# A change to a kernel

A Trainium2 kernel in Tile. Each change is traced through the code before it is run; then its result is given, and at the end why.

## The inputs

From the reference program:

~~~python
D_MODEL = 1024
BATCH = 1
SEQ = 256
DEPTH = 1
MOBA_HEADS = 8
MOBA_HEAD_DIM = 64
MOBA_BLOCK = 256
MOBA_TOPK = 3
MOBA_Q_CHUNK = 64
DIFF_HEADS = 4
DIFF_HEAD_DIM = 64
ATTN_Q_BLOCK = 128
ROPE_THETA = 10000.0
N_GROUPS = 4
EXPERTS_PER_GROUP = 8
N_EXPERTS = N_GROUPS * EXPERTS_PER_GROUP
EXPERT_TOPK = 2
D_EXPERT = 512
NORM_EPS = 1e-6
NEG_INF = -1e30
MOBA_WIDTH = MOBA_HEADS * MOBA_HEAD_DIM
DIFF_QK_WIDTH = DIFF_HEADS * 2 * DIFF_HEAD_DIM
DIFF_V_WIDTH = DIFF_HEADS * 2 * DIFF_HEAD_DIM
_SEGMENTS = (MOBA_WIDTH, MOBA_WIDTH, MOBA_WIDTH, DIFF_QK_WIDTH, DIFF_QK_WIDTH, DIFF_V_WIDTH, D_MODEL, D_MODEL)
IN_WIDTH = sum(_SEGMENTS)
IN_SPLITS = tuple(int(s) for s in np.cumsum(_SEGMENTS)[:-1])
kernel_name = 'hybrid_moba_diffattn_hmoe_adaln'
_drawn_inputs = setup_inputs
def setup_inputs(seed: int = 0) -> dict:
    key = jax.random.key(seed)
    ks = jax.random.split(key, 24)
    D = D_MODEL
    def nrm(k, shape, scale):
        return jax.random.normal(k, shape, jnp.float32) * scale
    return {
        'x': nrm(ks[0], (BATCH, SEQ, D), 1.0),
        'c': nrm(ks[1], (BATCH, D), 1.0),
        'w_ada': nrm(ks[2], (DEPTH, D, 6 * D), 0.5 * D ** -0.5),
        'b_ada': nrm(ks[3], (DEPTH, 6 * D), 0.02),
        'norm1_g': 1.0 + nrm(ks[4], (DEPTH, D), 0.02),
        'w_in': nrm(ks[5], (DEPTH, D, IN_WIDTH), D ** -0.5),
        'lambda_q1': nrm(ks[6], (DEPTH, DIFF_HEAD_DIM), 0.1),
        'lambda_k1': nrm(ks[7], (DEPTH, DIFF_HEAD_DIM), 0.1),
        'lambda_q2': nrm(ks[8], (DEPTH, DIFF_HEAD_DIM), 0.1),
        'lambda_k2': nrm(ks[9], (DEPTH, DIFF_HEAD_DIM), 0.1),
        'diff_subln_g': 1.0 + nrm(ks[10], (DEPTH, 2 * DIFF_HEAD_DIM), 0.02),
        'w_proj_moba': nrm(ks[11], (DEPTH, MOBA_WIDTH, D), MOBA_WIDTH ** -0.5),
        'w_proj_diff': nrm(ks[12], (DEPTH, DIFF_V_WIDTH, D), DIFF_V_WIDTH ** -0.5),
        'w_out': nrm(ks[13], (DEPTH, D, D), D ** -0.5),
        'norm2_g': 1.0 + nrm(ks[14], (DEPTH, D), 0.02),
        'w_group': nrm(ks[15], (DEPTH, D, N_GROUPS), D ** -0.5),
        'b_group': nrm(ks[16], (DEPTH, N_GROUPS), 0.01),
        'w_expert': nrm(ks[17], (DEPTH, D, N_EXPERTS), D ** -0.5),
        'b_expert': nrm(ks[18], (DEPTH, N_EXPERTS), 0.01),
        'w_gate': nrm(ks[19], (DEPTH, N_EXPERTS, D, D_EXPERT), D ** -0.5),
        'w_up': nrm(ks[20], (DEPTH, N_EXPERTS, D, D_EXPERT), D ** -0.5),
        'w_down': nrm(ks[21], (DEPTH, N_EXPERTS, D_EXPERT, D), D_EXPERT ** -0.5),
        'final_g': 1.0 + nrm(ks[22], (D,), 0.02),
    }
def setup_inputs(seed=0):
    import zlib
    import numpy as np
    out = dict(_drawn_inputs(seed))
    spreads = {}
    factors = {'b_ada': 2.98,
     'norm1_g': 7.835,
     'lambda_q1': 64.0,
     'lambda_k1': 5.392,
     'lambda_q2': 4.232,
     'lambda_k2': 8.0,
     'diff_subln_g': 8.0,
     'norm2_g': 5.443,
     'b_group': 8.0,
     'b_expert': 8.0,
     'final_g': 8.065}
    for name, (base, spread) in spreads.items():
        noise = np.random.default_rng([zlib.crc32(name.encode()), seed]).standard_normal(out[name].shape)
        drawn = base * np.exp(spread * noise) if base else spread * noise
        out[name] = jnp.asarray(drawn.astype(out[name].dtype))
    for name, factor in factors.items():
        out[name] = (out[name] * factor).astype(out[name].dtype)
    return out
~~~

## The kernel

This version passes the check below. Parts that the changes do not touch are left out, as marked.

~~~python
from contextlib import ExitStack
import numpy as np
import concourse.bass as bass
import concourse.tile as tile
from concourse import mybir
from concourse.bass import ds
from concourse._compat import with_exitstack
F32 = mybir.dt.float32
F32R = mybir.dt.float32r
BF = mybir.dt.bfloat16
I32 = mybir.dt.int32
U32 = mybir.dt.uint32
AF = mybir.ActivationFunctionType
OP = mybir.AluOpType
AX = mybir.AxisListType
PSUM = bass.MemoryType.PSUM
D = 1024
S = 256
KC = 8
NE = 32
FE = 512
EPS = 1e-6
NEG = -1e30
LAM_INIT = 0.8 - 0.6 * 1.0
SLOT = 8192
NSLOT = 26.75
NOV = 15
OV_AT = NE - 3
FGP = 512
VE_SPLITS = range(0, 12, 2)
ROPE_GP = ()
XTRA = 3
UNITS = ((4, (4,)), (3, (5,)), (5, (8, 9)), (6, (6,)), (7, (7,)), (8, (10,)), (9, (11,)))
DMA_SCRATCH = 1024
PLACES = {"x": 25, "xH": 24, "xL": 23, "xn": 22, "xT": 21, "hT": 20, "wsp0": 14, "cpad": 26,
# ... lines 36 to 41 left out
def constants():
    inv = (np.float32(1.0) / (np.float32(10000.0) ** (np.arange(0, 64, 2, dtype=np.float32) / np.float32(64)))).astype(np.float32)
    ang = np.arange(S, dtype=np.float32)[:, None] * inv[None, :]
    cos = np.cos(ang).astype(np.float32)
    sin = np.sin(ang).astype(np.float32)
    c = np.concatenate([cos, cos, -sin, sin], axis=1)
    return np.ascontiguousarray(c.reshape(2, 128, 2, 64).transpose(1, 0, 2, 3))
class Arena:
    def __init__(self, nc, size):
        self.nc = nc
        self.base = (nc.sbuf_base + 31) // 32 * 32
        nc.alloc_sbuf_tensor("arena", [128, self.base - nc.sbuf_base + size], mybir.dt.uint8)
        self.free = [(0, size)]
        self.n = 0
    def at(self, off, shape, dt, name):
        self.n += 1
        cols = int(np.prod(shape))
        t = self.nc.alloc_sbuf_tensor_at(f"{name}_{self.n}", [128, cols], dt, offset=self.base + off).ap()
        if len(shape) > 1:
            names = "abcde"[:len(shape)]
            t = t.rearrange(f"p ({' '.join(names)}) -> p {' '.join(names)}", **dict(zip(names[1:], shape[1:])))
        return t
    def get(self, size, high=False):
        best = None
        for i, (o, n) in enumerate(self.free):
            if n >= size and (best is None or high and n <= self.free[best][1]):
                best = i
        if best is None:
# ... lines 70 to 77 left out
    def take(self, off, size):
        (o, n), = [f for f in self.free if f[0] <= off and off + size <= f[0] + f[1]]
        self.free.remove((o, n))
        self.free.extend(f for f in ((o, off - o), (off + size, o + n - off - size)) if f[1])
        self.free.sort()
        return off, size
    def put(self, r):
        self.free.append(r)
        self.free.sort()
        out = []
        for o, n in self.free:
            if out and out[-1][0] + out[-1][1] == o:
                out[-1] = (out[-1][0], out[-1][1] + n)
            else:
                out.append((o, n))
        self.free = out
@with_exitstack
def tile_block(ctx: ExitStack, tc: tile.TileContext, d, out):
    nc = tc.nc
    sp, ve, sc, te, gp = nc.sync, nc.vector, nc.scalar, nc.tensor, nc.gpsimd
    ctx.enter_context(tc.manual_schedule(engines={mybir.EngineType.SP}))
    ar = Arena(nc, int(NSLOT * SLOT))
    cp = ctx.enter_context(tc.tile_pool(name="cp", bufs=1))
    small = ctx.enter_context(tc.tile_pool(name="small", bufs=2))
    psw = ctx.enter_context(tc.tile_pool(name="psw", bufs=4, space=PSUM))
    acc_es = ExitStack()
    psa = acc_es.enter_context(tc.tile_pool(name="psa", bufs=4, space=PSUM))
    def wk(name):
        return psw.tile([128, 512], F32, tag="wk", name=name)
    def v3(ap, k):
        return ap.rearrange("p (k n) -> p k n", k=k)
    def kp(ap):
        return ap.rearrange("(k p) n -> p k n", p=128)
    held = {}
    def room(name, size):
        if name not in held:
            held[name] = ar.take(int(PLACES[name] * SLOT), size) if name in PLACES else ar.get(size, True)
            assert held[name] is not None, (name, ar.free)
    def big(name, shape, dt=F32):
        room(name, 4 * int(np.prod(shape)))
        return ar.at(held[name][0], shape, dt, name)
    wanted = []
    def want(name, size):
        wanted.append((name, size))
    def drop(name):
        ar.put(held.pop(name))
    def cut(name, size):
        o, n = held[name]
        held[name] = (o, n - size)
        ar.put((o + n - size, size))
    class Turn:
        def __init__(self, name, size, bufs):
            self.name, self.size, self.bufs, self.i = name, size, bufs, 0
            room(name, size * bufs)
        def new(self, shape, dt=F32, name=None):
            off = held[self.name][0] + self.size * (self.i % self.bufs)
            self.i += 1
            return ar.at(off, shape, dt, name or self.name)
    WIDTHS = (256, 256, 256, 256)
    LAST = tuple((sum(WIDTHS[:i]), w) for i, w in enumerate(WIDTHS))
    order = []
    def both(kind, *units):
        for n in units:
            order.extend((kind, n, h) for h in range(2))
# ... lines 142 to 159 left out
    def feed():
        while wanted:
            name, size = wanted[0]
            r = ar.get(size, True)
            if r is None:
                return
            held[name] = r
            wanted.pop(0)
        while state["i"] < len(order) and (state["i"] == 0 or order[state["i"] - 1] != state["end"]):
            u = order[state["i"]]
            kind, n, h = u
            shape = [4, 512]
            if kind == "gu":
                shape = [2, 2, 512]
            elif kind == "adc":
                shape = [8, 256]
            elif kind == "winq":
                shape = [2, 512]
            elif kind == "dn":
                shape = [2, 1024] if n < NE - 1 else [4, LAST[h][1]]
            r = ar.get(4 * int(np.prod(shape)))
            if r is None:
                return
            t = ar.at(r[0], shape, F32, kind)
            rows, cols = slice(512 * h, 512 * h + 512), slice(512 * n, 512 * n + 512)
            if kind == "gu":
                rows = slice(256 * h, 256 * h + 256)
                sp.dma_start(t[:, 0], kp(d["w_gate"][0, n, rows, :]))
                sp.dma_start(t[:, 1], kp(d["w_up"][0, n, rows, :]))
            elif kind == "adc":
                c = D * n + 256 * h
                sp.dma_start(t, kp(d["w_ada"][0, :, c:c + 256]))
            elif kind == "winq":
                sp.dma_start(t, kp(d["w_in"][0, 256 * h:256 * h + 256, cols]))
            elif kind == "dn" and n < NE - 1:
                sp.dma_start(t, kp(d["w_down"][0, n, 256 * h:256 * h + 256, :]))
            elif kind == "dn":
                c, w = LAST[h]
                sp.dma_start(t, kp(d["w_down"][0, n, :, c:c + w]))
            else:
                src = {"ada": "w_ada", "win": "w_in", "wpm": "w_proj_moba", "wpd": "w_proj_diff", "wo": "w_out"}[kind]
                sp.dma_start(t, kp(d[src][0, rows, cols]))
            held[u] = r
            got[u] = t
            state["i"] += 1
            if extras and state["i"] > XTRA:
                extras.pop(0)()
            if u == state["end"]:
                return
    def upto(u):
        state["end"] = u
        feed()
    def done(u):
        del got[u]
        drop(u)
    crow = cp.tile([KC, 128], F32, name="crow")
    vrow, wrow = big("vrow", [128])[0:R_N], big("wrow", [128])[0:R_M]
    gp.memset(wrow, 0.0)
    def row_load(eng, dst, n):
        eng.dma_start(dst, d[n].rearrange("(k p) -> k p" if n == "final_g" else "o (k p) -> (o k) p", p=128))
# ... lines 220 to 240 left out
    io128 = cp.tile([128, 128], F32, name="io128")
    gp.iota(io128, pattern=[[1, 128]], base=0, channel_multiplier=0, allow_small_or_imprecise_dtypes=True)
    pix = cp.tile([128, 1], F32, name="pix")
    gp.iota(pix, pattern=[[1, 1]], base=0, channel_multiplier=1, allow_small_or_imprecise_dtypes=True)
    ident = cp.tile([128, 128], F32, name="ident")
    ve.tensor_scalar(ident, io128, pix, None, op0=OP.is_equal)
    ones = cp.tile([128, 128], F32, name="ones")
    ve.memset(ones, 1.0)
    nhalf = cp.tile([128, 1], F32, name="nhalf")
    ve.memset(nhalf, -0.5)
    cpad = big("cpad", [KC, 32])
    ccol = cp.tile([128, KC], F32, name="ccol")
    gp.memset(cpad, 0.0)
    oneb = cp.tile([128, 128], BF, name="oneb")
    gp.memset(oneb, 1.0)
    def warm(n, ps):
        for _ in range(n):
            te.matmul(ps, oneb, oneb[:, None, :].to_broadcast([128, 4, 128]), start=True, stop=True,
                      skip_group_check=True)
    def rstd(ss, n, name):
        w = ss.shape[-1]
        m = small.tile([128, 8], F32, tag="r_m", bufs=3, name=name + "m")[:, :w]
        y = small.tile([128, 8], F32, tag="r_y", bufs=4, name=name + "y")[:, :w]
        u = small.tile([128, 8], F32, tag="r_u", bufs=3, name=name + "u")[:, :w]
# ... lines 265 to 274 left out
    vec = cp.tile([128, R_N], F32, name="vec")
    gb1 = cp.tile([128, 2, KC], F32, name="gb1")
    def columns(rows, n, name):
        p = wk(name)
        te.transpose(p[:, :n], rows, ident[:n, :n])
        return p[:, :n]
    def scale_base(i, g, b):
        ve.scalar_tensor_tensor(gb1[:, i, :], vec[:, b:b + 8], 1.0, g, op0=OP.add, op1=OP.mult)
    modT = cp.tile([128, 5, KC], F32, name="modT")
    parts = {}
    turns["part"] = Turn("part", 2048, 2)
    def ada_part(part, w, k0):
        for j in range(w.shape[1]):
            k = k0 + j
            if k == 0:
                ve.tensor_scalar(part, w[:, j, :], ccol[:, k:k + 1], None, op0=OP.mult)
            else:
                ve.scalar_tensor_tensor(part, w[:, j, :], ccol[:, k:k + 1], part, op0=OP.mult, op1=OP.add)
    def ada_first(q):
        p = wk(f"adc{q}")
        part = parts["first"] = turns["part"].new([2, 256])
        for i, n in enumerate((1, 0)):
            w = got[("adc", n, q)]
            o = p[:, 256 * i:256 * i + 256]
            if q and i == 0:
                ada_part(part[:, 0, :], w, 0)
            else:
# ... lines 302 to 305 left out
    def ada_first_sum(q):
        part, r = parts["first"], wk(f"adq{q}")
        k = slice(2 * q, 2 * q + 2)
        for i in range(2):
            for j in range(2):
                te.matmul(r[:, 2 * i + j:2 * i + j + 1], part[:, i, 128 * j:128 * j + 128], ones[:, 0:1], start=True,
                          stop=True)
        ve.tensor_tensor(modT[:, 0, k], r[:, 0:2], vec[:, R_N1 + 2 * q:R_N1 + 2 * q + 2], op=OP.mult)
        ve.tensor_tensor(modT[:, 0, k], modT[:, 0, k], gb1[:, 0, k], op=OP.add)
        ve.tensor_tensor(modT[:, 1, k], r[:, 2:4], vec[:, R_B + 2 * q:R_B + 2 * q + 2], op=OP.add)
    def ada_ve(u):
        parts[u] = turns["part"].new([512])
        for h in range(2):
            ada_part(parts[u], got[("ada", u, h)], 4 * h)
            done(("ada", u, h))
            feed()
# ... lines 322 to 341 left out
    def rows_of(q, i, k0, n, width=128):
        for k in range(n):
            te.matmul(q[:, 128 * k:128 * k + 128], modT[:, i, k0 + k:k0 + k + 1].to_broadcast([128, width]), ident,
                      start=True, stop=True, skip_group_check=True)
    manual = ExitStack()
    manual.enter_context(tc.manual_schedule(engines={mybir.EngineType.PE}))
    ss1 = cp.tile([128, 2], F32, name="ss1")
    wps = wk("warm")
    warm(12, wps)
    sc.activation(ccol, columns(crow, KC, "crow"), AF.Silu)
    sc.activation(cpad[:, :, 0], ccol, AF.Copy)
# ... lines 353 to 368 left out
    def make_h(k0):
        for k in range(k0, k0 + 2):
            ve.tensor_scalar(hT[:, k, :], xT[:, k, :], modT[:, 0, k:k + 1], modT[:, 1, k:k + 1],
                             op0=OP.mult, op1=OP.add)
            sc.activation(xH[:, k, :], hT[:, k, :], AF.Copy)
            ve.tensor_sub(xL[:, k, :], hT[:, k, :], xH[:, k, :].bitcast(F32))
    nsplit = [0]
    def split(w, k0, n, name):
        t = turns["wsp"].new([2, n, 512], F32R, name)
        wh, wl = t[:, 0], t[:, 1]
        sc.activation(wh, w[:, k0:k0 + n, :], AF.Copy)
        eng = ve if nsplit[0] in VE_SPLITS else gp
        nsplit[0] += 1
        eng.tensor_sub(wl, w[:, k0:k0 + n, :], wh.bitcast(F32))
        return wh, wl
    def piece(acc, chunk, lh, ll, k0, last, ts=(0, 1)):
        wh, wl = chunk
        n = wh.shape[1]
        for k in range(n):
            for t in ts:
                s = slice(128 * t, 128 * t + 128)
                te.matmul(acc[t], lh[:, k0 + k, s], wh[:, k, :], start=k0 + k == 0, stop=False)
                te.matmul(acc[t], ll[:, k0 + k, s], wh[:, k, :], start=False, stop=False)
                te.matmul(acc[t], lh[:, k0 + k, s], wl[:, k, :], start=False, stop=last and k == n - 1)
    def half(acc, u, lh, ll, h, last, tail=False):
        w = got[u]
        chunks = []
        for c in range(4):
            chunks.append(split(w, c, 1, f"{u[0]}{u[1]}{u[2]}{c}"))
            if not tail:
                piece(acc, chunks[c], lh, ll, 4 * h + c, last and c == 3)
        for t in range(2) if tail else ():
            for c in range(4):
                piece(acc, chunks[c], lh, ll, 4 * h + c, last and c == 3, (t,))
        done(u)
        feed()
    def accs(name):
        return [psa.tile([128, 512], F32, tag="acc", name=f"{name}_{t}") for t in range(2)]
    def product(units, lh, ll, name, tail=False):
        acc = accs(name)
        for h, u in enumerate(units):
            last = h == len(units) - 1
            if last and tail:
                turns["wsp"].bufs, turns["wsp"].i = 4, 0
                cut("wsp", held["wsp"][1] - 2 * SLOT)
            half(acc, u, lh, ll, h, last, tail and last)
        return acc
    def in_proj(u):
        return product([("win", u, 0), ("win", u, 1)], xH, xL, f"in{u}")
    ada_first(0)
    ada_first_sum(0)
    acck, accq, accv = accs("ink"), accs("inq"), [wk(f"inv{t}") for t in range(2)]
    warm(4, acck[0])
    make_h(0)
    upto(("winq", 2, 3))
# ... lines 424 to 469 left out
    wge = cp.tile([128, KC, 40], F32, name="wge")
    bge = cp.tile([1, 40], F32, name="bge")
# ... lines 472 to 476 left out
    wec = cp.tile([128, R_M], F32, name="wec")
    ve.tensor_copy(wec, columns(wrow, R_M, "wec_ps"))
    scale_base(1, wec[:, R_N2:R_N2 + 8], R_B + 32)
    gsub = cp.tile([128, 1], F32, name="gsub")
    ve.tensor_scalar(gsub, wec[:, R_SUB:R_SUB + 1], 1.0 - LAM_INIT, None, op0=OP.mult)
    lpr = cp.tile([64, 2], F32, name="lpr")
# ... lines 483 to 485 left out
    nlam = cp.tile([128, 4], F32, name="nlam")
# ... lines 487 to 490 left out
    TQ = ((0, slice(0, 128), slice(0, 128)), (1, slice(128, 384), slice(0, 256)))
    def softmax(qk, c, nm):
# ... lines 493 to 499 left out
        for r in range(2):
            p = p_t.new([384])
            m = small.tile([128, 4], F32, tag="sm", bufs=6, name=f"m{nm}{c}{r}")
# ... lines 503 to 510 left out
    def transpose_p(p, nm):
        q = wk(f"pt{nm}")
        for i in range(3):
            te.transpose(q[:, 128 * i:128 * i + 128], p[:, 128 * i:128 * i + 128], ident)
        pt = pt_t.new([384])
        sc.activation(pt, q[:, 0:384], AF.Copy)
        return pt
# ... lines 518 to 520 left out
            for t, cols, keys in TQ:
                ve.tensor_scalar(p[:, cols], p[:, cols], m[:, 2 + t:3 + t], None, op0=OP.mult)
            pts.append(transpose_p(p, f"m{c}{r}"))
        o = wk(f"om{c}")
        for kt in range(2):
            for r in range(2):
                hd = 2 * c + r
                te.matmul(o[64 * r:64 * r + 64, 128 * kt:256], vm[:, kt, 64 * hd:64 * hd + 64],
                          pts[r][:, 256 * kt:256 + 128 * kt], start=kt == 0, stop=kt == 1)
        sc.activation(omf[:, c, :], o[:, 0:256], AF.Copy)
    qkd = ar.at(held["qk"][0], [2, 4, S], F32, "qkd")
    def adas(u):
        for a in dict(UNITS)[u]:
            ada_ve(a)
            ada_sum(a)
    rope(in_proj(4), qkd[:, 1], "kd")
    adas(4)
    rope(in_proj(3), qkd[:, 0], "qd", -0.125)
    adas(3)
    vd_ = ar.at(held["v"][0], [2, 512], F32, "vd")
    acc = in_proj(5)
    for t in range(2):
        sc.activation(vd_[:, t, :], acc[t], AF.Copy)
    adas(5)
    ods = ar.at(held["rope"][0], [2, 512], F32, "ods")
    od = [wk(f"od{t}") for t in range(2)]
    for h in range(4):
        (p1, m1), (p2, m2) = softmax(qkd, h, "d")
        ve.tensor_scalar(m2[:, 2:4], m2[:, 2:4], nlam, None, op0=OP.mult)
        for t, cols, keys in TQ:
            ve.tensor_scalar(p1[:, cols], p1[:, cols], m1[:, 2 + t:3 + t], None, op0=OP.mult)
            ve.scalar_tensor_tensor(p1[:, cols], p2[:, cols], m2[:, 2 + t:3 + t], p1[:, cols], op0=OP.mult, op1=OP.add)
        pt = transpose_p(p1, f"d{h}")
        vs = slice(128 * h, 128 * h + 128)
        te.matmul(od[0][:, vs], pt[:, 0:128], vd_[:, 0, vs], start=True, stop=True)
        te.matmul(od[1][:, vs], pt[:, 128:256], vd_[:, 0, vs], start=True, stop=False)
        te.matmul(od[1][:, vs], pt[:, 256:384], vd_[:, 1, vs], start=False, stop=True)
    for n in ("wrow", "brow", "cs", "mask", "p", "pt"):
        drop(n)
    sig = [big("sig0", [2, D])]
    feed()
    def gate(u):
        acc = in_proj(u)
        i, n = (u - 6) // 2, (u - 6) % 2
        for t in range(2):
            sc.activation(sig[i][:, t, 512 * n:512 * n + 512], acc[t], AF.Sigmoid)
    gate(6)
    adas(6)
    sd = small.tile([128, 8], F32, tag="sd", name="sd")
    for t in range(2):
        for h in range(4):
            vs = slice(128 * h, 128 * h + 128)
            sc.activation(ods[:, t, vs], od[t][:, vs], AF.Square, accum_out=sd[:, 4 * t + h:4 * t + h + 1])
    rsd = rstd(sd, 128, "rsd")
    omd = ar.at(held["qk"][0], [2, 4, S], F32R, "omd")
    for t in range(2):
        for h in range(4):
            vs = slice(128 * h, 128 * h + 128)
            ve.tensor_scalar(ods[:, t, vs], od[t][:, vs], rsd[:, 4 * t + h:4 * t + h + 1], None, op0=OP.mult)
        p = wk(f"odt{t}")
        for h in range(4):
            te.transpose(p[:, 128 * h:128 * h + 128], ods[:, t, 128 * h:128 * h + 128], ident)
        ts = slice(128 * t, 128 * t + 128)
        sc.activation(omd[:, 0, :, ts], v3(p, 4), AF.Copy, scale=gsub)
        ve.scalar_tensor_tensor(omd[:, 1, :, ts], v3(p, 4), gsub, omd[:, 0, :, ts].bitcast(F32),
                                op0=OP.mult, op1=OP.subtract)
    for n in ("part", "v", "rope"):
        drop(n)
    sig.append(big("sig1", [2, D]))
    omh = big("omh", [4, S], F32R)
    turns["part"] = Turn("part1", 2048, 1)
    feed()
    for u in (7, 8, 9):
        gate(u)
        adas(u)
    oml = ar.at(held["omf"][0], [4, S], F32R, "oml")
    sc.activation(omh, omf, AF.Copy)
    gp.tensor_sub(oml, omf, omh.bitcast(F32))
    drop("part1")
    drop("xH")
    drop("xL")
    mH, mL = big("mH", [KC, S], F32R), big("mL", [KC, S], F32R)
    feed()
    for n in range(2):
        y = [product([(kind, n, 0)], h, l, f"{kind}{n}")
             for kind, h, l in (("wpm", omh, oml), ("wpd", omd[:, 0], omd[:, 1]))]
        cols = slice(512 * n, 512 * n + 512)
        for t in range(2):
            for b in range(2):
                ve.tensor_tensor(sig[b][:, t, cols], sig[b][:, t, cols], y[b][t], op=OP.mult)
            ve.tensor_tensor(sig[0][:, t, cols], sig[0][:, t, cols], sig[1][:, t, cols], op=OP.add)
            p = wk(f"mt{n}{t}")
            for i in range(4):
                te.transpose(p[:, 128 * i:128 * i + 128], sig[0][:, t, 512 * n + 128 * i:512 * n + 128 * i + 128],
                             ident)
            ts = slice(128 * t, 128 * t + 128)
            sc.activation(mH[:, 4 * n:4 * n + 4, ts], v3(p, 4), AF.Copy)
            ve.tensor_sub(mL[:, 4 * n:4 * n + 4, ts], v3(p, 4), mH[:, 4 * n:4 * n + 4, ts].bitcast(F32))
    for n in ("sig0", "sig1", "omf", "omh", "qk"):
        drop(n)
    x2T = big("x2T", [4, S])
    feed()
    ve.tensor_scalar(modT[:, 2, :], modT[:, 2, :], -0.5, None, op0=OP.mult)
    iom = cp.tile([128, NE], F32, name="iom")
    gp.iota(iom, pattern=[[1, NE]], base=0, channel_multiplier=0, allow_small_or_imprecise_dtypes=True)
    gof = cp.tile([128, 4, 8], F32, name="gof")
    gp.iota(gof, pattern=[[1, 4], [0, 8]], base=0, channel_multiplier=0, allow_small_or_imprecise_dtypes=True)
    slots = cp.tile([128, 4, 32], F32, name="slots")
    gp.iota(slots, pattern=[[512, 4], [1, 32]], base=0, channel_multiplier=0, allow_small_or_imprecise_dtypes=True)
    slots = slots.rearrange("p a b -> p (a b)")
    e512 = cp.tile([1, NE], BF, name="e512")
    ve.tensor_scalar(e512, iom[0:1, :], 512.0, None, op0=OP.mult)
    trib = cp.tile([128, 128], BF, name="trib")
    ve.tensor_scalar(trib, io128, pix, None, op0=OP.is_gt)
    cb_ps = wk("cb_ps")
    for k in range(KC):
        te.matmul(cb_ps[0:1, 0:40], modT[:, 3, k:k + 1], wge[:, k, :], start=k == 0, stop=k == KC - 1)
    ve.tensor_tensor(bge, cb_ps[0:1, 0:40], bge, op=OP.add)
    for k in range(KC):
        ve.tensor_scalar(wge[:, k, :], wge[:, k, :], modT[:, 2, k:k + 1], None, op0=OP.mult)
    te.matmul(cb_ps[:, 64:104], ones[0:1, :], bge, start=True, stop=True)
    cb = cp.tile([128, 40], F32, name="cb")
    ve.tensor_copy(cb, cb_ps[:, 64:104])
    def rt(shape, name, dt=F32):
        return cp.tile([128] + shape, dt, name=name, bufs=1)
    ss2, ms2, m2 = rt([2, 2], "ss2"), rt([2], "ms2"), rt([2], "m2")
    lp = [wk(f"lg{t}") for t in range(2)]
    for n in range(2):
        acc = product([("wo", n, 0), ("wo", n, 1)], mH, mL, f"wo{n}", tail=n == 1)
        cols = slice(512 * n, 512 * n + 512)
        for t in range(2):
            ts = slice(128 * t, 128 * t + 128)
            ve.tensor_tensor(acc[t], acc[t], g1b[n], op=OP.mult)
            ve.tensor_tensor(x_sb[:, t, cols], x_sb[:, t, cols], acc[t], op=OP.add)
            p = wk(f"x2t{t}{n}")
            for i in range(4):
                te.transpose(p[:, 128 * i:128 * i + 128], x_sb[:, t, 512 * n + 128 * i:512 * n + 128 * i + 128], ident)
            sc.activation(acc[t], x_sb[:, t, cols], AF.Square, accum_out=ss2[:, t, n:n + 1])
            if (n, t) == (1, 1):
                ve.tensor_copy(x2T[:, :, ts], v3(p, 4))
            else:
                sc.activation(x2T[:, :, ts], v3(p, 4), AF.Copy)
            for k in range(4 * n, 4 * n + 4):
                te.matmul(lp[t][:, 0:40], x2T[:, k - 4 * n, ts], wge[:, k, :], start=k == 0, stop=k == KC - 1)
            if n == 0:
                ve.tensor_scalar(ms2[:, t:t + 1], ss2[:, t, 0:1], 1.0 / D, EPS, op0=OP.mult, op1=OP.add)
        drop(f"g1b{n}")
    acc_es.close()
    for n in ("mH", "mL", "wsp", "x2T"):
        drop(n)
    lg = rt([2, 40], "lg")
    mt = rt([2, NE], "mt", BF)
    idx = rt([2, 2], "idx")
    v8 = rt([2, 8], "v8")
    g8 = rt([2, 8], "g8")
    rs2 = rt([2, 1], "rs2")
    ms = rt([2, 2], "ms")
    pj = rt([NE], "pj")
    pos_ps = wk("pos_ps")
    pos = pos_ps[:, 0:2 * NE].rearrange("p (t n) -> p t n", t=2)
    for t in range(2):
        m, u = m2[:, t:t + 1], rt([2], f"u2{t}")
        r = rs2[:, t, :]
        ve.scalar_tensor_tensor(m, ss2[:, t, 1:2], 1.0 / D, ms2[:, t:t + 1], op0=OP.mult, op1=OP.add)
        gp.tensor_tensor(u[:, 0:1], m, nhalf, op=OP.pow)
        ve.scalar_tensor_tensor(u[:, 1:2], u[:, 0:1], m, u[:, 0:1], op0=OP.mult, op1=OP.mult)
        ve.scalar_tensor_tensor(r, u[:, 1:2], -3.0, u[:, 0:1], op0=OP.add, op1=OP.mult)
        ve.scalar_tensor_tensor(lg[:, t, :], lp[t][:, 0:40], r, cb, op0=OP.mult, op1=OP.add)
        gi = rt([8], f"gi{t}", U32)
        gf = rt([1], f"gf{t}")
        ve.max(g8[:, t, :], lg[:, t, 0:8])
        ve.max_index(gi, g8[:, t, :], lg[:, t, 0:8])
        ve.tensor_copy(gf, gi[:, 0:1])
        me = rt([NE], f"me{t}")
        ve.tensor_scalar(me, gof.rearrange("p a b -> p (a b)"), gf, NEG, op0=OP.not_equal, op1=OP.mult)
        ve.tensor_tensor(me, me, lg[:, t, 8:40], op=OP.add)
        ei = rt([8], f"ei{t}", U32)
        ve.max(v8[:, t, :], me)
        ve.max_index(ei, v8[:, t, :], me)
        ve.tensor_copy(idx[:, t, :], ei[:, 0:2])
        oh = rt([NE], f"oh{t}")
        ve.tensor_scalar(oh, iom, idx[:, t, 0:1], None, op0=OP.is_equal)
        ve.scalar_tensor_tensor(mt[:, t, :], iom, idx[:, t, 1:2], oh, op0=OP.is_equal, op1=OP.add)
        te.matmul(pos[:, t, :], oneb[0:1, :], e512, start=True, stop=False)
        if t == 1:
            te.matmul(pos[:, t, :], oneb, mt[:, 0, :], start=False, stop=False)
        te.matmul(pos[:, t, :], trib, mt[:, t, :], start=False, stop=True)
        for i in range(2):
            ve.scalar_tensor_tensor(pj, iom, idx[:, t, i:i + 1], pos[:, t, :],
                                    op0=OP.is_equal, op1=OP.mult, accum_out=ms[:, t, i:i + 1])
    psy = ctx.enter_context(tc.tile_pool(name="psy", bufs=1, space=PSUM, reuse_waits="tile"))
    y = psy.tile([128, 2, D], F32, name="y")
    class Batch:
        def __init__(self, base, piece, mb=None, width=128):
            self.base, self.width = base, width
            o = held[piece][0]
            for n, shape in (("t1", [2, width]), ("pr", [2, width]), ("tw", [2, width]), ("xe", [KC, width])):
                setattr(self, n, ar.at(o, shape, F32, n))
                o += 4 * int(np.prod(shape))
            self.outs = piece + "o"
            self.mb = ms if mb is None else mb
            if base and mb is None:
                self.mb = small.tile([128, 2, 2], F32, tag="mb", name=f"mb{base}")
                ve.tensor_scalar(self.mb, ms, -16.0 * base, None, op0=OP.add)
        def out_piece(self):
            o = held[self.outs][0]
            self.pt, self.dq = ar.at(o, [S], F32, "pt"), ar.at(o + 4 * S, [D], F32, "dq")
        def one_hots(self, s):
            for t in range(2):
                ve.tensor_scalar(self.t1[:, t, s], slots[:, s], self.mb[:, t, 0:1], None, op0=OP.is_equal)
                ve.scalar_tensor_tensor(self.pr[:, t, s], slots[:, s], self.mb[:, t, 1:2], self.t1[:, t, s],
                                        op0=OP.is_equal, op1=OP.add)
                ve.tensor_scalar(self.pr[:, t, s], self.pr[:, t, s], rs2[:, t, :], None, op0=OP.mult)
        def gather(self, s):
            w = s.stop - s.start
            self.one_hots(s)
            for g in range(2):
                p = wk(f"xe{self.base}{s.start}{g}")
                for i in range(4):
                    k = 4 * g + i
                    for t in range(2):
                        te.matmul(p[:, w * i:w * i + w], x_sb[:, t, 128 * k:128 * k + 128], self.pr[:, t, s],
                                  start=t == 0, stop=t == 1)
                for i in range(4):
                    k = 4 * g + i
                    ve.tensor_scalar(self.xe[:, k, s], p[:, w * i:w * i + w], modT[:, 2, k:k + 1], modT[:, 3, k:k + 1],
                                     op0=OP.mult, op1=OP.add)
        def gather_first(self):
            s = slice(0, 32)
            self.one_hots(s)
            p = wk(f"xr{self.base}")
            for t in range(2):
                for j in range(4):
                    te.matmul(p[32 * j:32 * j + 32, 0:256], self.pr[:, t, s], x_sb[:, t, 256 * j:256 * j + 256],
                              start=t == 0, stop=t == 1)
            r = self.tw.rearrange("p t n -> p (t n)")
            sc.activation(r, p[:, 0:256], AF.Copy)
            q = wk(f"xs{self.base}")
            for h in range(2):
                te.transpose(q[:, 128 * h:128 * h + 128], r[:, 128 * h:128 * h + 128], ident)
            src = q[:, 0:256].rearrange("p (h j s) -> p h j s", h=2, j=4)
            xe = self.xe[:, :, s].rearrange("p (j h) s -> p h j s", h=2)
            sc2, sh2 = (modT[:, i, :].rearrange("p (j h) -> p h j", h=2)[:, :, :, None].to_broadcast([128, 2, 4, 32])
                        for i in (2, 3))
            ve.tensor_tensor(xe, src, sc2, op=OP.mult)
            ve.tensor_tensor(xe, xe, sh2, op=OP.add)
        def weights(self):
            w = self.width
            for t in range(2):
                ve.tensor_scalar(self.tw[:, t, :], slots[:, 0:w], self.mb[:, t, 1:2], wts[:, t, 1:2], op0=OP.is_equal,
                                 op1=OP.mult)
                ve.scalar_tensor_tensor(self.tw[:, t, :], self.t1[:, t, :], wts[:, t, 0:1], self.tw[:, t, :],
                                        op0=OP.mult, op1=OP.add)
            p = wk(f"pt{self.base}")
            for t in range(2):
                te.transpose(p[0:w, 128 * t:128 * t + 128], self.tw[:, t, :], ident)
            sc.activation(self.pt[0:w, :], p[0:w, 0:256], AF.Copy)
        def combine(self, rows, last=False):
            for t in range(2):
                for n in range(2):
                    te.matmul(y[:, t, 512 * n:512 * n + 512], self.pt[rows, 128 * t:128 * t + 128],
                              self.dq[rows, 512 * n:512 * n + 512], start=False, stop=last, skip_group_check=True)
    BATCH, OUTS = 7 * 1024, 5 * 1024
    want("batch0", BATCH)
    feed()
    cur = Batch(0, "batch0")
    hid_t = Turn("hid", 512, 2)
    hq_t = Turn("hq", 512, 2)
    feed()
    cur.gather_first()
    g2g = [None]
    def swiglu(gu, nm):
        hid = hid_t.new([128])
        sc.activation(hid, gu[:, 0:128], AF.Silu)
        ve.tensor_tensor(hid, hid, gu[:, 128:256], op=OP.mult)
        tp = wk(f"tp{nm}")
        te.transpose(tp[:, 0:128], hid, ident)
        hq = hq_t.new([128])
        sc.activation(hq, tp[:, 0:128], AF.Copy)
        return hq
    def up(gu, xe, w, first, last):
        for j in range(4):
            te.matmul(gu[32 * j:32 * j + 32, 0:256], xe, w[:, :, 128 * j:128 * j + 128], start=first, stop=last)
    def down(dn, hq, w, k):
        for j in range(4):
            te.matmul(dn[32 * j:32 * j + 32, 0:256], hq[:, 32 * k:32 * k + 32], w[:, 256 * j:256 * j + 256],
                      start=k == 0, stop=k == 3)
    def scale_g2(dq, s, dn):
        for j in range(4):
            r = slice(32 * j, 32 * j + 32)
            ve.tensor_tensor(dq[s, 256 * j:256 * j + 256], dn[r, 0:256], g2g[0][r, :], op=OP.mult)
    def hidden(e, b):
        s = slice(32 * (e % 4), 32 * (e % 4) + 32)
        gu = wk(f"gu{e}")
        for q in range(4):
            w = got[("gu", e, q)]
            for k in range(2):
                up(gu, b.xe[:, 2 * q + k, s], w[:, :, k, :], (q, k) == (0, 0), (q, k) == (3, 1))
            done(("gu", e, q))
            feed()
            if e == NE - 1:
                warm(3, y[:, 0, 0:512])
        return swiglu(gu, e)
    def outputs(e, b, hq):
        if e == 0:
            g2g[0] = big("g2g", [256])
            q = wk("g2g")
            for j in range(4):
                rows_of(q[32 * j:32 * j + 32], 4, 2 * j, 2, 32)
            ve.tensor_copy(g2g[0], q[:, 0:256])
        dn = wk(f"dn{e}")
        for i in range(2):
            w = got[("dn", e, i)]
            if (e, i) == (0, 0):
                want(b.outs, OUTS)
            for k in range(2):
                down(dn, hq, w[:, k, :], 2 * i + k)
            done(("dn", e, i))
            feed()
            if e == NE - 2:
                warm((4, 2)[i], y[:, 0, 0:512])
        if e == 0:
            b.out_piece()
        scale_g2(b.dq, slice(32 * (e % 4), 32 * (e % 4) + 32), dn)
    def last_outputs(hq, b):
        e = NE - 1
        tail = len(LAST) - 1
        m3, ss3 = rt([2], "m3"), rt([2, tail + 2], "ss3")
        ve.memset(ss3[:, :, tail + 1], EPS * D)
        with tc.manual_schedule(engines={mybir.EngineType.PE, mybir.EngineType.DVE, mybir.EngineType.Activation}):
            def first(i):
                c, n = LAST[i]
                n //= 4
                dn = wk(f"dn{e}{i}")
                w = got[("dn", e, i)]
                for k in range(4):
                    for j in range(4):
                        te.matmul(dn[32 * j:32 * j + 32, 0:n], hq[:, 32 * k:32 * k + 32], w[:, k, n * j:n * j + n],
                                  start=k == 0, stop=k == 3)
                for j in range(4):
                    r = slice(32 * j, 32 * j + 32)
                    ve.tensor_tensor(b.dq[96:128, c + n * j:c + n * j + n], dn[r, 0:n], g2p[r, c // 4:c // 4 + n],
                                     op=OP.mult)
            first(0)
            for i, (c, n) in enumerate(LAST):
                cols = slice(c, c + n)
                if i < tail:
                    first(i + 1)
                if i == 0:
                    warm(0, y[:, 0, 0:512])
                z = wk(f"z{i}")
                for t in range(2):
                    te.matmul(z[:, n * t:n * t + n], b.pt[:, 128 * t:128 * t + 128], b.dq[:, cols], start=True, stop=True)
                ve.tensor_tensor(fo[:, :, cols], v3(z[:, 0:2 * n], 2), ysb[:, :, cols], op=OP.add)
                sc.activation(junk[:, 0:n], fo[:, 0, cols], AF.Square, accum_out=ss3[:, 0, i:i + 1])
                if i < tail - 1:
                    sc.activation(junk[:, 0:n], fo[:, 1, cols], AF.Square, accum_out=ss3[:, 1, i:i + 1])
                else:
                    ve.scalar_tensor_tensor(junk2[:, 0:n], fo[:, 1, cols], 1.0, fo[:, 1, cols], op0=OP.mult,
                                            op1=OP.mult, accum_out=ss3[:, 1, i:i + 1])
                if c < FGP:
                    gp.tensor_tensor(fo[:, :, cols], fo[:, :, cols], fg[:, None, cols].to_broadcast([128, 2, n]),
                                     op=OP.mult)
            ve.tensor_reduce(m3, ss3, axis=AX.X, op=OP.add)
            q3, u3, r3 = rt([2], "q3"), rt([2], "u3"), rt([2], "r3")
            gp.tensor_tensor(q3, m3, nhalf.to_broadcast([128, 2]), op=OP.pow)
            for t in range(2):
                ve.scalar_tensor_tensor(u3[:, t:t + 1], q3[:, t:t + 1], m3[:, t:t + 1], q3[:, t:t + 1], op0=OP.mult,
                                        op1=OP.mult)
            for t in range(2):
                ve.scalar_tensor_tensor(r3[:, t:t + 1], u3[:, t:t + 1], -3.0, q3[:, t:t + 1], op0=OP.add, op1=OP.mult)
            for t in range(2):
                r, rows = r3[:, t:t + 1], slice(128 * t, 128 * t + 128)
                sc.activation(fo[:, t, 0:FGP], fo[:, t, 0:FGP], AF.Copy, scale=r)
                ve.scalar_tensor_tensor(fo[:, t, FGP:D], fo[:, t, FGP:D], r, fg[:, FGP:D], op0=OP.mult, op1=OP.mult)
                for cols in (slice(0, FGP), slice(FGP, D)):
                    sp.dma_start(out[0, rows, cols], fo[:, t, cols])
    def first_rows():
        for t in range(2):
            for n in range(2):
                te.matmul(y[:, t, 512 * n:512 * n + 512], ident, x_sb[:, t, 512 * n:512 * n + 512],
                          start=True, stop=False, skip_group_check=True)
    wts = rt([2, 2], "wts")
    gw = rt([2, 1], "gw")
    nmx = rt([2, 1], "nmx")
    def pick_weights():
        ve.tensor_scalar(nmx, g8[:, :, 0:1], -1.0, None, op0=OP.mult)
        for t in range(2):
            sc.activation(rt([4], f"gx{t}"), lg[:, t, 0:4], AF.Exp, bias=nmx[:, t, :], accum_out=gw[:, t, :])
        ve.tensor_tensor(wts[:, :, 1:2], v8[:, :, 1:2], v8[:, :, 0:1], op=OP.subtract)
        sc.activation(wts[:, :, 1:2], wts[:, :, 1:2], AF.Exp)
        ve.scalar_tensor_tensor(wts[:, :, 0:1], wts[:, :, 1:2], 1.0, gw, op0=OP.add, op1=OP.mult)
        ve.reciprocal(wts[:, :, 0:1], wts[:, :, 0:1])
        ve.tensor_tensor(wts[:, :, 1:2], wts[:, :, 1:2], wts[:, :, 0:1], op=OP.mult)
    mo = rt([2, 2], "mo")
    tbi = rt([NOV + 1], "tbi", I32)
    def overflow_rows():
        le = big("le", [NOV * NE + 8 * NE])
        o, le = le[:, NOV * NE:], le[:, 0:NOV * NE].rearrange("p (a b) -> p a b", a=NOV)
        cnt, nch, inc, exc, *oj = (o[:, NE * i:NE * i + NE] for i in range(8))
        cnt_ps = wk("cnt_ps")
        for t in range(2):
            te.matmul(cnt_ps[:, 0:NE], oneb, mt[:, t, :], start=t == 0, stop=t == 1)
        ve.tensor_copy(cnt, cnt_ps[:, 0:NE])
        ve.tensor_scalar(nch, cnt, 32.0, None, op0=OP.is_gt)
        for j in range(2, 8):
            ve.scalar_tensor_tensor(nch, cnt, 32.0 * j, nch, op0=OP.is_gt, op1=OP.add)
        ve.tensor_tensor_scan(inc, ones[:, 0:NE], nch, 0.0, op0=OP.mult, op1=OP.add)
        ve.tensor_tensor(exc, inc, nch, op=OP.subtract)
        tbf = rt([NOV + 1], "tbf")
        ve.tensor_tensor(le[0:1], inc[0:1, None, :].to_broadcast([1, NOV, NE]),
                         io128[0:1, 0:NOV, None].to_broadcast([1, NOV, NE]), op=OP.is_le)
        ve.tensor_reduce(tbf[0:1, 0:NOV], le[0:1], axis=AX.X, op=OP.add)
        ve.tensor_scalar(tbf[0:1, 0:NOV], tbf[0:1, 0:NOV], NE - 1.0, None, op0=OP.min)
        ve.tensor_copy(tbf[0:1, NOV:NOV + 1], inc[0:1, NE - 1:NE])
        ve.tensor_copy(tbi[0:1], tbf[0:1])
        ob = rt([2, 2], "ob")
        for t in range(2):
            for i in range(2):
                ve.scalar_tensor_tensor(oj[2 * t + i], iom, idx[:, t, i:i + 1], exc, op0=OP.is_equal,
                                        op1=OP.mult, accum_out=ob[:, t, i:i + 1])
        po, vd = rt([2, 2], "po"), rt([2, 2], "vd")
        ve.scalar_tensor_tensor(po, idx, -512.0, ms, op0=OP.mult, op1=OP.add)
        ve.scalar_tensor_tensor(mo, ob, 32.0, po, op0=OP.mult, op1=OP.add)
        ve.tensor_scalar(vd, po, 32.0, None, op0=OP.is_ge)
        ve.scalar_tensor_tensor(mo, mo, -31.0, vd, op0=OP.add, op1=OP.mult)
        ve.tensor_scalar(mo, mo, -1.0, None, op0=OP.add)
        drop("le")
    def overflow():
        assert state["i"] == len(order)
        wb = big("wb", [2, 1024])
        b = Batch("ov", "ov", mo, 32)
        b.out_piece()
        n = nc.values_load(tbi[0:1, NOV:NOV + 1], min_val=0, max_val=NOV)
        with tc.If(n > 0):
            with tc.For_i(0, n) as i:
                e = sp.value_load(tbi[0:1, ds(i, 1)], min_val=0, max_val=NE - 1)
                b.gather(slice(0, 32))
                b.weights()
                ve.tensor_scalar(mo, mo, -32.0, None, op0=OP.add)
                gu = wk("ogu")
                for k in range(KC):
                    w = v3(wb[:, k % 2, :], 2)
                    rows = slice(128 * k, 128 * k + 128)
                    sp.dma_start(w[:, 0, :], d["w_gate"][0, ds(e, 1), rows, :].rearrange("o p n -> (o p) n"))
                    sp.dma_start(w[:, 1, :], d["w_up"][0, ds(e, 1), rows, :].rearrange("o p n -> (o p) n"))
                    up(gu, b.xe[:, k, :], w, k == 0, k == KC - 1)
                hq = swiglu(gu, "o")
                dn = wk("odn")
                for k in range(4):
                    w = wb[:, k % 2, :]
                    sp.dma_start(w, d["w_down"][0, ds(e, 1), 128 * k:128 * k + 128, :].rearrange("o p n -> (o p) n"))
                    down(dn, hq, w, k)
                scale_g2(b.dq, slice(0, 32), dn)
                b.combine(slice(0, 32))
        drop("ov")
        drop("ovo")
        drop("wb")
        feed()
    nxt = None
    for e in range(NE):
        if e % 4 == 0 and e >= 4:
            cur.out_piece()
        if e == OV_AT - 2:
            want("wb", SLOT)
            want("ov", 2 * 1024)
            want("ovo", OUTS)
        hq = hidden(e, cur)
        if e == NE - 2:
            with tc.manual_schedule(engines={mybir.EngineType.PE}):
                hq, hl = hidden(NE - 1, cur), hq
                warm(3, y[:, 0, 0:512])
                outputs(e, cur, hl)
                last_outputs(hq, cur)
            break
        outputs(e, cur, hq)
        if e == 0:
            cur.gather(slice(32, 128))
            first_rows()
            pick_weights()
            overflow_rows()
        if e % 4 == 0:
            cur.weights()
        if e == 1:
            want("batch1", BATCH)
            want("batch1o", OUTS)
        if e % 4 == 2 and e + 4 < NE:
            nxt = Batch(32 * (e + 2), f"batch{(e + 2) // 4 % 2}")
            nxt.gather(slice(0, 128))
        if e == NE - 6:
            for n, k in (("tail", 4096 + 2048 + 1024), ("fo", SLOT)):
                want(n, k)
        if e == NE - 4:
            o = held["tail"][0]
            fg, junk, junk2, g2p = (ar.at(o + i, [n], F32, "tail")
                                    for i, n in ((0, D), (4096, 256), (5120, 256), (6144, 256)))
            fo = big("fo", [2, D])
            for n in range(2):
                q = wk(f"fg{n}")
                for k in range(4):
                    te.matmul(q[:, 128 * k:128 * k + 128],
                              wec[:, R_F + 4 * n + k:R_F + 4 * n + k + 1].to_broadcast([128, 128]), ident,
                              start=True, stop=True, skip_group_check=True)
                ve.tensor_scalar(fg[:, 512 * n:512 * n + 512], q, -16.0, None, op0=OP.mult)
            q = wk("g2p")
            for c, n in LAST:
                n //= 4
                for j in range(4):
                    k, i = divmod(c + n * j, 128)
                    te.matmul(q[32 * j:32 * j + 32, c // 4:c // 4 + n], modT[:, 4, k:k + 1].to_broadcast([128, 32]),
                              ident[:, i:i + n], start=True, stop=True, skip_group_check=True)
            ve.tensor_copy(g2p, q[:, 0:256])
        if e == OV_AT:
            overflow()
            ysb = ar.at(held["x"][0], [2, D], F32, "ysb")
            for t in range(2):
                sc.activation(ysb[:, t, :], y[:, t, :], AF.Copy)
        if e % 4 == 3:
            cur.combine(slice(0, 128), e == NE - 5)
            cur = nxt
_INS = ['x', 'c', 'w_ada', 'b_ada', 'norm1_g', 'w_in', 'lambda_q1', 'lambda_k1', 'lambda_q2', 'lambda_k2',
        'diff_subln_g', 'w_proj_moba', 'w_proj_diff', 'w_out', 'norm2_g', 'w_group', 'b_group', 'w_expert',
        'b_expert', 'w_gate', 'w_up', 'w_down', 'final_g']
def kernel(**inputs):
    import concourse.bacc as _bacc
    from concourse.bass_utils import run_bass_kernel_spmd as _run
    nc = _bacc.Bacc("TRN2", target_bir_lowering=False, num_devices=1, dynamic_dma_scratch_size=DMA_SCRATCH)
    arrays, aps = {}, {}
    for name in _INS + ["consts"]:
        a = np.ascontiguousarray(inputs[name]) if name != "consts" else constants()
        arrays[f"in_{name}_dram"] = a
        aps[name] = nc.dram_tensor(f"in_{name}_dram", a.shape, mybir.dt.from_np(a.dtype), kind="ExternalInput").ap()
    o = nc.dram_tensor("out_0_dram", (1, S, D), F32, kind="ExternalOutput").ap()
    with tile.TileContext(nc) as tc:
        tile_block(tc, aps, o)
    r = _run(nc, [arrays], core_ids=[0])
    return r.results[0]["out_0_dram"]
~~~

## The check

Each version is built for the chip and then run in the instruction-level simulator with its race detector on. The run must end, and the outputs must be finite and agree with the reference within bounds. A version can fail by a data race, a semaphore race, a deadlock, NaN or inf, wrong values, a read of memory that it has not written, or a refusal by the build. The simulator fills memory that was never written with NaN and refuses most reads of bytes that still belong to an earlier tile. Tile gives a tile its slot at its first write; tiles of one tag take their slots in the order in which the code first writes them, while other ready work may be reordered; a deadlock over slots is found when the kernel is built. The race detector takes semaphore waits and drains, with what follows from them, as order. Queue order serves between TensorE's matmuls and transposes, except in the row-tile case below; on another engine it does not order a compute instruction's write after an earlier compute instruction's read, whatever the distance. It also counts as data races, when nothing orders them, two engines on one PSUM bank and 32-partition quadrant, reads included; two matmuls from different row tiles of one tiling mode into one bank and quadrant; and two Pool instructions in which different Q7 cores both read or both write the same 16 partitions, the cores being counted from each operand's start partition. A wait on an engine's compute instruction covers its earlier compute instructions. Most reads of SBUF or PSUM bytes last written under another tensor's name are refused, padding included.

## Change 1, to the kernel above

~~~diff
--- before.py
+++ after.py
@@ -718,6 +718,7 @@
                 setattr(self, n, ar.at(o, shape, F32, n))
                 o += 4 * int(np.prod(shape))
             self.outs = piece + "o"
+            self.ready = 0
             self.mb = ms if mb is None else mb
             if base and mb is None:
                 self.mb = small.tile([128, 2, 2], F32, tag="mb", name=f"mb{base}")
@@ -733,7 +734,8 @@
                 ve.tensor_scalar(self.pr[:, t, s], self.pr[:, t, s], rs2[:, t, :], None, op0=OP.mult)
         def gather(self, s):
             w = s.stop - s.start
-            self.one_hots(s)
+            if self.ready < s.stop:
+                self.one_hots(s)
             for g in range(2):
                 p = wk(f"xe{self.base}{s.start}{g}")
                 for i in range(4):
@@ -748,6 +750,7 @@
         def gather_first(self):
             s = slice(0, 32)
             self.one_hots(s)
+            self.ready = s.stop
             p = wk(f"xr{self.base}")
             for t in range(2):
                 for j in range(4):
@@ -756,6 +759,7 @@
             r = self.tw.rearrange("p t n -> p (t n)")
             sc.activation(r, p[:, 0:256], AF.Copy)
             q = wk(f"xs{self.base}")
+            warm(3, y[:, 0, 0:512])
             for h in range(2):
                 te.transpose(q[:, 128 * h:128 * h + 128], r[:, 128 * h:128 * h + 128], ident)
             src = q[:, 0:256].rearrange("p (h j s) -> p h j s", h=2, j=4)
@@ -764,6 +768,9 @@
                         for i in (2, 3))
             ve.tensor_tensor(xe, src, sc2, op=OP.mult)
             ve.tensor_tensor(xe, xe, sh2, op=OP.add)
+            warm(3, y[:, 0, 0:512])
+            self.one_hots(slice(32, 128))
+            self.ready = 128
         def weights(self):
             w = self.width
             for t in range(2):
@@ -787,7 +794,6 @@
     hid_t = Turn("hid", 512, 2)
     hq_t = Turn("hq", 512, 2)
     feed()
-    cur.gather_first()
     g2g = [None]
     def swiglu(gu, nm):
         hid = hid_t.new([128])
@@ -977,6 +983,10 @@
         drop("ovo")
         drop("wb")
         feed()
+    with tc.manual_schedule(engines={mybir.EngineType.PE, mybir.EngineType.DVE}):
+        cur.gather_first()
+        pick_weights()
+        overflow_rows()
     nxt = None
     for e in range(NE):
         if e % 4 == 0 and e >= 4:
@@ -997,9 +1007,7 @@
         if e == 0:
             cur.gather(slice(32, 128))
             first_rows()
-            pick_weights()
-            overflow_rows()
-        if e % 4 == 0:
+        if e % 4 == 0 and e:
             cur.weights()
         if e == 1:
             want("batch1", BATCH)
~~~

### Trace

1. The hunks, in the diff's order.
 - Hunk 1: `self.ready = 0` on each `Batch`, a Python integer with no memory.
 - Hunk 2: `gather` calls `one_hots(s)` only if `self.ready < s.stop`; this touches `t1` and `pr`.
 - Hunk 3: `gather_first` sets `self.ready = s.stop`, which is 32.
 - Hunk 4: `warm(3, y[:, 0, 0:512])` before the two transposes into `q`; it touches the first bank of `y`.
 - Hunk 5: another such `warm`, then `one_hots(slice(32, 128))` and `self.ready = 128`.
 - Hunk 6: the early `cur.gather_first()` is removed.
 - Hunk 7: before the loop, under a manual schedule of PE and DVE, come `cur.gather_first()`, `pick_weights()` and `overflow_rows()`. Tags and names: `wk`, `wts`, `gw`, `mo`, `tbi`, arena name `le`.
 - Hunk 8: at `e == 0` the calls of `pick_weights` and `overflow_rows` go; the guard of `cur.weights()` becomes `e % 4 == 0 and e`. It touches `tw` and `pt`.

2. Are the one-hots still complete for every batch? For batch 0, `gather_first` writes columns 0:32, then 32:128, of `t1` and `pr`. At `e == 0`, `cur.gather(slice(32, 128))` compares 128 < 128, skips, and reads `pr[:, t, 32:128]`, which hunk 5 wrote. For base 32 onward, `ready` is 0 and `s.stop` is 128, so the one-hots are made. For the overflow batch, `ready` stays 0 and 0 < 32, so each loop trip builds them from the current `mo`. This closes on the default of `ready`.

3. Does the warm-up spoil `y`? `warm` writes bank 0 of `y[:, 0, :]` with start and stop set. At `e == 0`, `first_rows` writes `y[:, t, 512 * n:...]` with `start=True` over all four banks, and combining matmuls come later with `start=False`. The Trainium skill's PSUM page says a `first_mm` matmul clears the bits over its bank and overwrites, so no warm value survives. The operands are `oneb`, a bf16 tile memset earlier, broadcast to 512 columns: one bank. All of these are TensorE matmuls, with no change of row tile. Nothing between them reads `y`.

4. Are the inputs of the moved helpers ready? `pick_weights` reads `g8`, `lg` and `v8`, written by the routing loop before `psy` is opened. `overflow_rows` reads `mt`, `idx` and `ms`, written in that same loop, along with `slots`-independent constants `iom`, `io128`, `ones` and `oneb`. `wts`, `gw`, `nmx`, `mo` and `tbi` are defined above the new block. GpSimd takes no new PSUM operand. The Exp instructions remain on ScalarE with dependencies that Tile tracks. This closes on the routing loop's writes.

5. Can the manual order block on a `wk` slot? The new order is `xr0`, `xs0`, then `cnt_ps`. `xr0` is read by a ScalarE copy, `xs0` by the DVE multiply, `cnt_ps` by a DVE copy that follows its matmuls. Earlier holders `lg0`, `lg1` and `pos_ps` have their last readers in the routing loop, ahead of this block. No PE instruction waits for a slot whose reader stands behind it on DVE, so no cycle is visible.

6. Is there room for `le` at its new time? It needs 4 * (15 * 32 + 8 * 32) = 2944 bytes. The outputs `g2g` (1024) and `batch0o` (5120) are no longer held before it, since `outputs(0, ...)` runs later. `get` is partly left out and `PLACES` is too, so the exact holes cannot be formed. The known holders are `x` 8192, `batch0` 7168, `hid` 1024 and `hq` 1024; of 219136 bytes that leaves 201728, which is 24 slots of 8192 and 5120 bytes. If prefetch fills 24 slots, 2944 bytes fit in the rest when the rest is contiguous and little else is held. This is not certain, but no printed line shows a refusal.

7. Who now writes batch 0's `pt`? The only writer is in `weights`: `sc.activation(self.pt[0:w, :], p[0:w, 0:256], AF.Copy)`. Calls of `weights` are `cur.weights()` in the loop and `b.weights()` in `overflow`, the latter on its own batch object. The loop by hand:
 - `e = 0`: `0 % 4 == 0 and 0` is false, so there is no call. `outputs(0, ...)` has already run `b.out_piece()`, so `pt` names 1024 bytes at the start of `batch0o`.
 - `e = 1, 2`: no call, since `e % 4` is not 0.
 - `e = 3`: no call; then `cur.combine(slice(0, 128), False)` runs.
 - `e = 4`: `cur` is already batch 1, since `cur = nxt` ran at the end of `e = 3`.
 Batch 0 therefore never gets a call.

8. Might the moved block supply it instead? `gather_first` writes `tw` as a staging area (`r = self.tw...`) and reads it into transposes, but touches no `pt`. `pick_weights` writes `wts`, `nmx`, `gw` and small tiles. `overflow_rows` writes `le`, `mo`, `tbi` and small tiles. `self.pt` does not even exist before `out_piece`, so nothing in the block could write it. The diff's line offsets agree from hunk to hunk (+10 at hunk 8), leaving no hidden added line.

9. What does `combine` at `e = 3` read? `self.pt[rows, 128 * t:128 * t + 128]` is the stationary operand of `te.matmul(y[:, t, ...], ..., start=False, ...)`, over partitions 0:128 and 256 columns. Under the name `pt` those bytes have no write. They lie in the arena at `batch0o`, which was free space, either used earlier by a weight chunk or activation buffer under another name, or never written. Both cases are a refused or unwritten read. The other operand, `dq`, is sound: `scale_g2` fills rows 0:32, 32:64, 64:96 and 96:128 for experts 0 to 3.

10. Later batches: at `e = 4, 8, ..., 28` the guard is true, `out_piece` runs just before, and `weights` writes `pt` ahead of its readers. Only batch 0 is affected.

11. Weighing: the missing write of batch 0's `pt` occurs on every schedule and is met at the first `combine`, long before any output comparison. The space for `le` is the sole earlier doubt, at the build, and the visible total favours it. The forecast is a read of bytes not written under `pt`, at the fourth expert.

Verdict before the run: it reads memory that it has not written, or goes out of bounds (chance of passing: 2 in 100).

### Result

The version read memory that it had not written, or went out of bounds.

~~~text
RuntimeError: Attempt to read data for sbuf tensor pt_280_2490 (id: 370) accessed memory that's potentially conflicting with
  - dn_206_1714 (line 59, id: 256)
~~~

## Trying a fix

Steps 7 and 9 found it: the guard `e % 4 == 0 and e` denies batch 0 its `weights()`, so `combine` at `e == 3` reads `pt_280_2490` (id 370) over bytes last written as the down-weight chunk `dn_206_1714` (id 256). The repair is that call after `out_piece` and before `combine`.

~~~diff
--- before.py
+++ after.py
@@ -1008,5 +1008,5 @@
             cur.gather(slice(32, 128))
             first_rows()
-        if e % 4 == 0 and e:
+        if e % 4 == 0:
             cur.weights()
         if e == 1:
~~~

At `e == 0` the call follows `out_piece` and the early `pick_weights`, so `pt`, `wts` and all 128 columns of `t1` exist, and `tw` is free after its staging use. Batch 0's `pt` is then written before `combine`. The failing version already passed the build, so `le` found room, and the call adds no arena piece, only one `wk` tile as in the original. The remaining risk is a race around the moved block that the first fault hid. Chance of passing: 88 in 100.

The patched version passed the check.

The run confirms that batch 0's missing `weights()` call was the fault, and that no race lay behind it in the simulator; the patched version was not run on a chip. The patch cures the fault, since `pt` is now written before `combine`. It gives up only the `and e` guard: the moved calls, the added `warm` calls and the early one-hots stay, passed together and not tested one by one.

## Why change 1 failed

The rule comes from the check's text: most reads of bytes last written under another tensor's name are refused. Before the change, `if e % 4 == 0:` also ran `cur.weights()` at `e == 0`, after `out_piece` and three experts ahead of the first `combine`. A chip would be harmed (not run): by the code, `combine` would multiply leftover `w_down` data into `y` in place of the routing weights of experts 0 to 3.

The trace in hindsight. The forecast was right. Step 7 decided it, by running the loop and finding no call for batch 0; step 9 followed the read. Step 9 left open what the bytes had held, and the result settles it as a `dn` chunk. Step 6 left the room for `le` uncertain, with `get` and `PLACES` partly left out; that the failing version reached the simulator settles that the build got past it. Step 2 speaks of "base 32 onward", but the first batch after batch 0 has base 128, from `Batch(32 * (e + 2), ...)` at `e == 2`; what the step concludes for the later batches holds.

To carry over. When a change makes a loop trip skip a call, find every write of the buffers the skipped call filled, and follow the batch it served to its first read.
